# A change to a kernel

A Trainium2 kernel in raw Bass. Each change is traced through the code before it is run; then its result is given, and at the end why.

## The inputs

From the reference program:

~~~python
D_MODEL = 1024
BATCH = 1
SEQ = 512
DEPTH = 2
POOL_GROUPS = 4
POOL_WINDOWS = (2, 4, 8, 16)
POOL_WIDTH = 3 * D_MODEL // 8
POOL_GROUP_DIM = POOL_WIDTH // POOL_GROUPS
CONV_WIDTH = 3 * D_MODEL // 8
HEAD_DIM = 64
DIL_CONFIGS = ((128, 1), (512, 4), (2048, 16))
HEADS_PER_GROUP = 4
ATTN_HEADS = HEADS_PER_GROUP * len(DIL_CONFIGS)
ATTN_WIDTH = ATTN_HEADS * HEAD_DIM
ATTN_OUT_WIDTH = HEADS_PER_GROUP * HEAD_DIM
ROT_DIM = HEAD_DIM // 4
ROPE_THETA = 500000.0
QUERY_BLOCK = 128
N_BRANCHES = 3
IN_SPLITS = (POOL_WIDTH, CONV_WIDTH, CONV_WIDTH, CONV_WIDTH, ATTN_WIDTH, ATTN_WIDTH, ATTN_WIDTH, N_BRANCHES * D_MODEL)
IN_WIDTH = POOL_WIDTH + 3 * CONV_WIDTH + 3 * ATTN_WIDTH + N_BRANCHES * D_MODEL
MEM_LEN = 256
MEM_HEADS = 4
MEM_HEAD_DIM = D_MODEL // 8
MEM_WIDTH = MEM_HEADS * MEM_HEAD_DIM
D_FF = ((8 * D_MODEL // 3 + 127) // 128) * 128
CONV_K = 3
RMS_EPS = 1e-6
GRID_W = 64
CTX_LEN = 256
ROPE_THETA_2 = 10000.0
NORM_EPS = 1e-6
NEG_INF = -1e30
C_V = 64
def setup_inputs(seed=0):
    out = dict(first_inputs(seed))
    for name, value in second_inputs(seed + 1).items():
        if name != "x":
            out[name + "_2"] = value
    return out
def setup_inputs(seed=0):
    import zlib
    import numpy as np
    out = dict(_drawn_inputs(seed))
    spreads = {}
    factors = {'ada_b_2': 5.683,
     'norm_g_2': 3.206,
     'ab_sink_2': 64.0,
     'diff_lambda_2': 8.0,
     'diff_subln_g_2': 8.0,
     'mla_q_norm_g_2': 8.0,
     'mla_kv_norm_g_2': 7.593}
    for name, (base, spread) in spreads.items():
        noise = np.random.default_rng([zlib.crc32(name.encode()), seed]).standard_normal(out[name].shape)
        drawn = base * np.exp(spread * noise) if base else spread * noise
        out[name] = jnp.asarray(drawn.astype(out[name].dtype))
    for name, factor in factors.items():
        out[name] = (out[name] * factor).astype(out[name].dtype)
    return out
~~~

## The kernel

This version passes the check below. Parts that the changes do not touch are left out, as marked.

~~~python
from contextlib import ExitStack
import numpy as np
import concourse.bass as bass
from concourse import mybir
ALU = mybir.AluOpType
ACT = mybir.ActivationFunctionType
F32 = mybir.dt.float32
F32R = mybir.dt.float32r
BF16 = mybir.dt.bfloat16
I32 = mybir.dt.int32
AX_X = mybir.AxisListType.X
P = 128
D = 1024
KT = D // P
SEQ = 512
CTX = 256
TC = SEQ + CTX
DEPTH = 2
FF = 2816
FT = FF // P
FF_PARTS = ((0, 8), (8, 8), (16, 6))
POOL_W = (2, 4, 8, 16)
PG = 96
CW = 384
CT = CW // P
HD = 64
AW = 768
Q1 = 4 * CW
K1 = Q1 + AW
# ... lines 30 to 35 stand in the diff
C_HEADS, C_QL, C_KVL, C_ROPE = 16, 384, 256, 32
AC = 256
MH = 4
# ... lines 39 to 49 left out
class Counts:
    def __init__(self):
        self.here, self.outer = {}, {}
    def start(self, sem, value, view=""):
        self.here[(sem.name, view)] = value
    def next(self, sem, k=1, view=""):
        key = (sem.name, view)
# ... lines 57 to 65 stand in the diff
def two_blocks(nc, A, out):
    with ExitStack() as ctx:
        low = 16512
        high = 229368
        class Region:
            def __init__(self, at, end):
                self.at, self.end = at, end
            def __call__(self, name, shape, dt=F32):
                n = int(np.prod(shape[1:])) * (2 if dt == BF16 else 4)
                t = nc.alloc_sbuf_tensor_at(name, shape, dt, offset=self.at)
                self.at += -(-n // 32) * 32
                assert self.at <= self.end, (name, self.at, self.end)
# ... lines 78 to 86 stand in the diff
        rope_c = keep("rope_c", [P, SEQ])
        rope_s = keep("rope_s", [P, SEQ])
        perm = keep("perm", [P, P])
        ones = keep("ones", [P, P])
        ident = keep("ident", [P, P])
# ... lines 92 to 99 left out
        hh = keep("hh", [P, KT, TC], F32R)
        hl = keep("hl", [P, KT, TC], F32R)
# ... lines 102 to 112 left out
        bih = z("bih", [P, 9, SEQ], F32R)
# ... lines 114 to 123 left out
        mgh = z("mgh", [P, KT, SEQ], F32R)
        mgl = z("mgl", [P, KT, SEQ], F32R)
# ... lines 126 to 128 left out
        poh = z("poh", [P, 4, SEQ], F32R)
        pol = z("pol", [P, 4, SEQ], F32R)
# ... lines 131 to 140 left out
        ofh = z("ofh", [P, 4, SEQ], F32R)
        ofl = z("ofl", [P, 4, SEQ], F32R)
# ... lines 143 to 184 left out
        o3h = z("o3h", [P, KT, SEQ], F32R)
        o3l = z("o3l", [P, KT, SEQ], F32R)
# ... lines 187 to 190 left out
        acc = [ctx.enter_context(nc.psum_tensor(f"acc{i}", [P, 2, 512], F32)) for i in range(2)]
        pt = ctx.enter_context(nc.psum_tensor("pt", [P, 2, 512], F32))
        ob = [ctx.enter_context(nc.psum_tensor(f"ob{i}", [P, 512], F32)) for i in range(2)]
# ... lines 194 to 209 left out
        def sem(name):
            return ctx.enter_context(nc.semaphore(name))
        loaded = sem("loaded")
        mask_in = sem("mask_in")
        ctx_in = sem("ctx_in")
# ... lines 215 to 221 stand in the diff
        acc_free = [sem(f"acc_free{i}") for i in range(2)]
        pt_free = sem("pt_free")
# ... lines 224 to 233 left out
        h_ready = sem("h_ready")
# ... lines 235 to 246 left out
        merged_ready = sem("merged_ready")
        conv_ready = sem("conv_ready")
        silu_ready = sem("silu_ready")
        act_ready = sem("act_ready")
# ... lines 251 to 259 left out
        feat_done, feat_hi, feat_ready = sem("feat_done"), sem("feat_hi"), sem("feat_ready")
# ... lines 261 to 268 left out
        pe_past, dve_past = sem("pe_past"), sem("dve_past")
        def past(e, s):
            e.sem_inc(s, 1)
# ... lines 272 to 274 left out
            return ap.rearrange("p (b n) -> p b n", b=nb(T)[0])
# ... lines 276 to 298 stand in the diff
            c.turn("acc")
            c.next(slab_done)
        def mm3(e, o, wh, wl, xh, xl, first, last):
# ... lines 302 to 319 stand in the diff
        K8 = [(k, k, P) for k in range(KT)]
# ... lines 321 to 323 left out
        def give(e, sems):
            for s in sems:
                e.sem_inc(s, 1)
        def pe_stats(e, c, T):
            b, n = nb(T)
            e.wait_ge(pt_free, c.next(pt_free))
            for k in range(KT):
                e.wait_ge(sq_ready, c.next(sq_ready))
                for i in range(b):
                    mm = e.matmul(pt[:, i, 0:n], ones[:, :], sq[:, k % 2, i * n:i * n + n],
                                  start=k == 0, stop=k == KT - 1)
                mm.then_inc(sq_used, 1)
        def act_rstd(e, c, T, scale=1.0):
# ... lines 337 to 357 left out
        def dve_apply(e, c, src, hi, lo, tiles, segs):
            e.wait_ge(rstd_ready, c.next(rstd_ready))
            tiles = list(tiles)
# ... lines 361 to 365 left out
            for k in tiles:
                if k + 1 in tiles:
                    if k > tiles[0]:
                        e.wait_ge(h_ready, c.next(h_ready, len(segs)))
                    scaled(k + 1)
                for a, b, _, B in segs:
                    e.wait_ge(h_hi, c.next(h_hi))
                    if B is None:
                        e.tensor_tensor(lo[:, k, a:b], t2[:, k % 2, a:b], hi[:, k, a:b].bitcast(F32),
                                        ALU.subtract).then_inc(h_ready, 1)
                    else:
                        e.scalar_tensor_tensor(out=lo[:, k, a:b], in0=t2[:, k % 2, a:b], scalar=B(k),
                                               in1=hi[:, k, a:b].bitcast(F32), op0=ALU.add,
                                               op1=ALU.subtract).then_inc(h_ready, 1)
# ... lines 380 to 397 stand in the diff
            if last:
                e.memset(ysum[:, 0:T], 0.0).then_inc(dve_step, 1)
                e.wait_ge(dve_step, c.next(dve_step))
                past(e, dve_past)
            def body(e, i):
                for j in range(2):
                    if unit:
                        dve_unit(e, c, 0, j)
                    s = c.turn("slab")
                    ym = y[:, bass.ds(2 * i + j, 1), :].rearrange("p o (b n) -> p (o b) n", b=nb(T)[0])
                    e.wait_ge(slab_done, c.next(slab_done))
                    if first:
                        e.tensor_scalar(ym, p3(acc[s], T), 1.0, None, ALU.mult).then_inc(dve_step, 1)
                    else:
                        e.tensor_tensor(ym, p3(acc[s], T), ym, ALU.add).then_inc(dve_step, 1)
                    e.wait_ge(dve_step, c.next(dve_step))
                    e.sem_inc(acc_free[s], 1)
                    if last:
                        e.tensor_tensor(v3(sq[:, j, 0:T], T), ym, ym, ALU.mult).then_inc(dve_step, 1)
                        e.wait_ge(dve_step, c.next(dve_step))
                        e.tensor_tensor(ysum[:, 0:T], ysum[:, 0:T], sq[:, j, 0:T], ALU.add).then_inc(dve_step, 1)
                        e.wait_ge(dve_step, c.next(dve_step))
                if unit:
                    dve_unit_out(e, c, 0, unit[0], i + unit[1])
# ... lines 422 to 424 left out
        def pe_postnorm(e, c, T):
# ... lines 426 to 428 left out
            for i in range(b):
                mm = e.matmul(pt[:, i, 0:n], ones[:, :], ysum[:, i * n:i * n + n], start=True, stop=True)
# ... lines 431 to 449 left out
        def pe_tiles(e, c, tiles, kts, xh, xl, fresh=0, tail_w=None):
            take(e, c, acc_free + [pt_free] + ob_free)
            def post(j):
# ... lines 453 to 456 left out
                if t["kind"] == "rope":
                    M = t["M"]
# ... lines 459 to 468 left out
            for j in range(len(tiles) + 1):
                if j < len(tiles):
                    t = tiles[j]
                    slab(e, c, t["T"], t.get("xh", xh), t.get("xl", xl), t.get("kts", kts), M=t["M"],
                         fresh=fresh if j == 0 else 0, free=False, c0=t.get("c0", 0))
# ... lines 474 to 480 left out
            e.wait_ge(tile_ready, c.next(tile_ready, len(tiles) - out))
# ... lines 482 to 492 stand in the diff
                    t = tiles[j - 1]
                    T, M = t["T"], t["M"]
                    e.wait_ge(slab_done, done if j == N else done - 1)
                    if j >= 3:
                        e.wait_ge(tile_ready, c.next(tile_ready))
                    e.activation(v3(t2raw(j - 1)[0:M, 0:T], T), p3(acc[bank[j - 1]], T, M), ACT.Copy)\
                     .then_inc(raw_ready, 1)
                if j >= 2 and tiles[j - 2]["kind"] != "v":
                    t = tiles[j - 2]
                    e.wait_ge(sum_ready, c.next(sum_ready))
                    e.activation(t["hi"], t.get("arrange", same)(t2[0:t["R"], j % 2, 0:t["T"]]), ACT.Copy)\
                     .then_inc(tile_hi, 1)
            c.next(tile_ready, min(2, N))
# ... lines 506 to 522 left out
        def dve_sum(e, c, t, j):
            T, M = t["T"], t["M"]
# ... lines 525 to 550 left out
        def pe_attention(e, c, its):
            N = len(its)
            take(e, c, acc_free + [pt_free])
            for n in range(N + 2):
                if n < N:
                    t = its[n]
                    S = acc[n % 2][:, :, :].rearrange("p b n -> p (b n)")
# ... lines 558 to 582 left out
        def act_attention(e, c, its):
            N = len(its)
            for n in range(N + 2):
                if n < N:
# ... lines 587 to 590 left out
                    S = acc[s][:, :, :].rearrange("p b n -> p (b n)")[:, c0:c0 + w]
# ... lines 592 to 640 left out
        def pe_diff(e, c, its):
            N = len(its)
            take(e, c, acc_free + [pt_free])
            for n in range(N + 2):
                def scores(m):
                    if n:
                        e.wait_ge(map_ready, c.next(map_ready))
                    for q_hi, q_lo, k_hi, k_lo, c0 in its[n]["maps"][m]:
                        S = acc[m][:, :, :].rearrange("p b n -> p (b n)")
# ... lines 650 to 672 left out
        def act_diff(e, c, its):
            N = len(its)
            for n in range(N + 1):
                def exps(m):
# ... lines 677 to 681 left out
                    S = acc[m][:, :, :].rearrange("p b n -> p (b n)")[:, c0:c0 + w]
# ... lines 683 to 694 left out
        def dve_diff(e, c, its):
# ... lines 696 to 698 left out
            for n in range(N + 2):
                def maxima(m):
                    t, k = its[n], 2 * (n % 2) + m
                    S = acc[m][:, :, :].rearrange("p b n -> p (b n)")[:, t["c0"]:t["c0"] + len(t["v"]) * P]
# ... lines 703 to 735 left out
        def pe_features(e, c, src, nf, nt, normed=KT):
            take(e, c, [pt_free])
            for f in range(nf):
                if f >= normed:
                    e.wait_ge(heads_normed, c.next(heads_normed, nt))
                if f >= (2 if nt == 4 else 1):
                    e.wait_ge(feat_ready, c.next(feat_ready))
                for r in range(nt):
# ... lines 744 to 751 stand in the diff
                src = pt[:, f % 2, :] if nt == 4 else pt[:, :, 0:384]
                dst = hi[:, f, :] if nt == 4 else v3(hi[:, f, :], TC)
                e.activation(arrange(dst), (lambda a: a.rearrange("p (r i) -> p r i", r=4))(src) if arrange is not same else src,
                             ACT.Copy).then_inc(feat_hi, 1)
        def dve_features(e, c, hi, lo, nf, nt, arrange=same, normed=KT):
            for f in range(nf):
# ... lines 758 to 763 left out
                src = pt[:, f % 2, :] if nt == 4 else pt[:, :, 0:384]
                if arrange is not same:
                    src = src.rearrange("p (r i) -> p r i", r=4)
# ... lines 767 to 772 stand in the diff
                w = A["ada_w_2"][bass.ds(l, 1), h * 512:h * 512 + 512, bass.ds(u * AC, AC)]
                e.dma_start(adaw[:, 4 * h:4 * h + 4, :], w.rearrange("o (k p) m -> p (o k) m", p=P)).then_inc(ada_in[h], 16)
        def dve_unit(e, c, b, half=None):
            for k in range(KT) if half is None else range(4 * half, 4 * half + 4):
# ... lines 777 to 790 left out
        def pe_unit(e, c, b):
            e.wait_ge(ada_sums, c.next(ada_sums))
            past(e, pe_past)
            for j in range(AC // P):
                for s in range(2):
                    mm = e.matmul(ob[b][:, 2 * j + s:2 * j + s + 1], adap[:, b, s, j * P:j * P + P], edge[:, 4, 0:1],
                                  start=True, stop=True)
            mm.then_inc(ada_done, 1)
        def dve_unit_out(e, c, b, l, u):
# ... lines 800 to 804 left out
            past(e, dve_past)
        def unit_of(part, down):
            before = sum(n // 2 for _, n in FF_PARTS[:part + down]) + KT // 2 * part
            return 1 + before
# ... lines 809 to 831 stand in the diff
            for p, (_, n) in enumerate(FF_PARTS):
                def up(e, i):
                    if conv:
# ... lines 835 to 841 stand in the diff
                                if conv:
                                    e.activation(zf[:, j, PAD:], acc[s][:, 0, :], ACT.Copy).then_inc(act_step, 1)
# ... lines 844 to 846 left out
                                else:
                                    e.activation(v3(sq[:, j, 0:T], T), p3(acc[s], T), ACT.Silu).then_inc(act_step, 1)
# ... lines 849 to 853 left out
                        if conv:
                            e.wait_ge(conv_ready, c.next(conv_ready))
                            e.activation(sq[:, j, 0:T], t2[:, j, 0:T], ACT.Silu).then_inc(silu_ready, 1)
                turns(e, c, n // 2, up)
                def down(e, i):
# ... lines 859 to 873 stand in the diff
                e.memset(zf[:, :, 0:PAD], 0.0).then_inc(dve_step, 1)
                e.wait_ge(dve_step, c.next(dve_step))
                past(e, dve_past)
            for p, (u0, n) in enumerate(FF_PARTS):
# ... lines 878 to 918 left out
                def body(e, i):
                    for j in range(2):
                        u = (2 * i + j + u0) * P
                        load(e, c, [(0, P, rows_of(up, l, 0, KT, u))])
                        load(e, c, [(0, P, rows_of(up, l, 0, KT, u + FF))])
                turns(e, c, n // 2, body)
                sp_cols(e, c, down, l, n, u0 * P)
        def sp_cols(e, c, W, l, kt, k0=0):
            def body(e, i):
                for j in range(2):
                    load(e, c, [(0, P, rows_of(W, l, k0, kt, (2 * i + j) * P))])
# ... lines 930 to 932 left out
        def _(sp):
# ... lines 934 to 953 left out
            def layer(e, l):
# ... lines 955 to 968 left out
                def gates(e, m):
                    for br in range(3):
                        load(e, c, [(0, P, rows_of(w_in, l, 0, KT, m * P + (G1 + br * D)))])
                    load(e, c, [(0, PG, rows_of(A["w_branch_a"], l, 0, 4, m * P, rows=PG)),
                                (4, P, rows_of(A["w_branch_b"], l, 0, 3, m * P)),
                                (7, P, rows_of(A["w_branch_c"], l, 0, 2, m * P))])
# ... lines 975 to 983 left out
            ab = A["ab_w_in_2"]
# ... lines 985 to 991 left out
            sp.dma_start(sink[:, :], A["ab_sink_2"][0].partition_broadcast(P)).then_inc(mask_in, 16)
# ... lines 993 to 1003 stand in the diff
            sp_cols(sp, c, A["ab_w_out_2"], 0, KT)
            sp_ffn(sp, c, 0, A["ffn_w13_2"], A["ffn_w2_2"])
            w = A["mla_w_in_2"]
            for j in range(2):
                load(sp, c, [(0, P, rows_of(w, 0, 0, KT, j * P))])
# ... lines 1009 to 1014 left out
            def heads_c(e, i):
                for j in range(MH):
                    load(e, c, [(0, P, rows_of(A["mla_wq_b_2"], 0, 0, 3, (MH * i + j) * PG, PG))], PG)
                    load(e, c, [(0, P, rows_of(A["mla_wkv_b_2"], 0, 0, 2, (MH * i + j) * P))])
# ... lines 1019 to 1023 left out
                sp.dma_start(out[0, r * P:r * P + P, :], outb[:, r, :]).then_inc(stored, 16)
            sp.wait_ge(stored, 64)
# ... lines 1026 to 1066 stand in the diff
            def qk(hi, lo, g):
                return dict(kind="rope", M=P, R=P, T=SEQ, hi=by_res_view(hi[:, g, :]), lo=by_res_view(lo[:, g, :]),
                            arrange=by_residue)
            tok = [slice(r, SEQ, RES) for r in range(RES)]
            return ([qk(qh, ql, g) for g in range(3)] + [qk(kh, kl, g) for g in range(3)]
                    + [dict(kind="v", M=P, T=SEQ, n=P, r0=0, tok=tok, v=vt[:, g, :, :]) for g in range(3)])
# ... lines 1073 to 1086 left out
        def tiles_mem():
            ctx_cols = [slice(i * P, i * P + P) for i in range(2)]
            return ([dict(kind="plain", M=P, R=P, T=CTX, hi=kmh[:, a, :], lo=kml[:, a, :]) for a in range(4)]
                    + [dict(kind="v", M=P, T=CTX, n=P, r0=0, tok=ctx_cols, v=vm[:, a, :, :]) for a in range(4)]
                    + [dict(kind="plain", M=P, R=P, T=SEQ, hi=qmh[:, a, :], lo=qml[:, a, :]) for a in range(4)])
# ... lines 1092 to 1096 left out
        def tile_kg():
            return [dict(kind="rope", M=P, R=P, T=TC, hi=kgh[:, :], lo=kgl[:, :]),
                    dict(kind="v", M=P, T=TC, n=P, r0=0, tok=all_tok, v=vg[:, :, :])]
        def tiles_ab():
            return [dict(kind="rope", M=P, R=P, T=TC, hi=qgh[:, :], lo=qgl[:, :]),
                    dict(kind="rope", M=P, R=P, T=TC, hi=qdh[:, :], lo=qdl[:, :]),
                    dict(kind="rope", M=P, R=P, T=TC, hi=kdh[:, :], lo=kdl[:, :]),
                    dict(kind="v", M=P, T=TC, n=P, r0=0, tok=all_tok, v=vd[:, :, :])]
# ... lines 1105 to 1118 left out
        def its_diff(t):
            def keys(m, r):
                rs, cs = slice(m * HD, m * HD + HD), slice(r * P, r * P + P)
                parts = [(0, SEQ), (SEQ, TC)] if r < 4 else [(SEQ, TC)]
                return [(qdh[rs, cs], qdl[rs, cs], kdh[rs, a:b], kdl[rs, a:b], a) for a, b in parts]
            return [dict(maps=[keys(m, r) for m in range(2)], v=[vd[:, i, :] for i in range(0 if r < 4 else 4, 6)],
                         c0=0 if r < 4 else SEQ, scale=HD ** -0.5, dst=ot2[:, r, bass.ds(t * P + 512, P)])
                    for r in range(6)]
        def tile_kr():
            return [dict(kind="rope", M=PG, R=PG, T=TC, hi=kch[0:PG, 0, :], lo=kcl[0:PG, 0, :])]
        def tiles_c():
            out_ = []
            for j in range(MH):
                out_ += [dict(kind="rope", M=PG, R=PG, T=SEQ, hi=qch[0:PG, j, :], lo=qcl[0:PG, j, :],
                              kts=[(k, k, P) for k in range(3)]),
                         dict(kind="kv", M=P, R=HD, T=TC, n=HD, r0=HD, tok=all_tok, v=vc[:, j, :, :],
                              hi=kch[0:HD, j, :], lo=kcl[0:HD, j, :], kts=[(k, 3 + k, P) for k in range(2)])]
            return out_
# ... lines 1137 to 1142 left out
        K9 = [[(k, k, PG) for k in range(4)], [(k, k, P) for k in range(4, 7)], [(k, k, P) for k in range(7, 9)]]
        @block.tensor
        def _(pe):
            c = Counts()
            give(pe, acc_free + [pt_free] + ob_free)
# ... lines 1148 to 1154 stand in the diff
                    if k >= 2:
                        e.wait_ge(lt_out, c.next(lt_out))
                    for r in range(n):
                        tr = e.transpose(acc[k % 2][:, 0, r * P:r * P + P], src[:, r, k * P:k * P + P], ident[:, :])
# ... lines 1159 to 1163 left out
            for t, n in enumerate(PAR_ROWS):
# ... lines 1165 to 1167 left out
                pe.transpose(acc[t % 2][0:w, 0, 0:n], prow[0:n, t, 0:w], ident[0:n, 0:n]).then_inc(lt_done, 1)
# ... lines 1169 to 1179 left out
            give(pe, acc_free)
            def layer(e, l):
                pe_stats(e, c, TC)
                for g in range(4):
# ... lines 1184 to 1230 stand in the diff
                pe_postnorm(e, c, SEQ)
            turns(pe, c, DEPTH, layer)
            pe.wait_ge(cin_in, 16 * DEPTH)
# ... lines 1234 to 1236 left out
            pe_tiles(pe, c, tile_kg(), K8, hh, hl, fresh=2)
            def heads_ab(e, t):
                pe_tiles(e, c, tiles_ab(), K8, hh, hl)
                pe_attention(e, c, its_ab(t))
# ... lines 1241 to 1247 stand in the diff
            pe_postnorm(pe, c, TC)
            pe_stats(pe, c, TC)
            for j in range(5):
                slab(pe, c, SEQ if j < 3 else TC, hh, hl, K8, fresh=2 if j == 0 else 0)
# ... lines 1252 to 1258 stand in the diff
                pe_tiles(e, c, tiles_c(), None, lath, latl)
# ... lines 1260 to 1266 stand in the diff
            pe_postnorm(pe, c, SEQ)
            take(pe, c, acc_free)
            pe.wait_ge(x_ready, KT * (1 + 3 * DEPTH + 2 * DEPTH))
# ... lines 1270 to 1276 left out
        def _(act):
# ... lines 1278 to 1288 left out
            act.wait_ge(set_done, 2 + len(PAR_ROWS))
# ... lines 1290 to 1300 stand in the diff
                        e.wait_ge(pool_ready, c.next(pool_ready))
                    e.activation(ub[0:PG, g % 2, PAD:], acc[s][0:PG, 0, :], ACT.Copy).then_inc(act_step, 1)
# ... lines 1303 to 1305 left out
                    e.wait_ge(sum_ready, c.next(sum_ready))
# ... lines 1307 to 1313 stand in the diff
                        e.wait_ge(bi_ready, c.next(bi_ready))
                    e.activation(bxs[:, i % 2, :], acc[s][:, 0, :], ACT.Copy).then_inc(act_step, 1)
# ... lines 1316 to 1359 stand in the diff
                act_ffn(e, c, SEQ, True, l=l)
                act_postnorm(e, c, SEQ)
            turns(act, c, DEPTH, layer)
# ... lines 1363 to 1404 stand in the diff
            c = Counts()
            for s in (slab_done, tr_done, pv_done):
                c.start(s, 2)
            def turned(e, col0, n, signal):
                for k in range(KT):
                    e.wait_ge(lt_done, c.next(lt_done))
                    e.tensor_copy(xres[:, k, col0:col0 + n * P], acc[k % 2][:, 0, 0:n * P]).then_inc(signal, 1)
            dve.memset(small[:, 63:64], EPS).then_inc(dve_step, 1)
            dve.wait_ge(dve_step, c.next(dve_step))
            for t, n in enumerate(PAR_ROWS):
                w = PG if t == 5 else P
                dve.wait_ge(lt_done, c.next(lt_done))
                dve.tensor_copy(par[0:w, t, 0:n], acc[t % 2][0:w, 0, 0:n]).then_inc(set_done, 1)
# ... lines 1418 to 1438 left out
            def layer(e, l):
# ... lines 1440 to 1515 left out
                def gates(e, m):
                    c.turn("slab"), c.turn("slab"), c.turn("slab")
                    s = c.turn("slab")
                    c.next(slab_done, 3)
                    e.wait_ge(slab_done, c.next(slab_done))
                    e.wait_ge(gate_ready, c.next(gate_ready, 3))
                    for b, o in enumerate((acc[s][:, 0, :], acc[s][:, 1, :], pt[:, 0, :])):
                        e.tensor_tensor(PROD[b], o, GATE[b], ALU.mult).then_inc(dve_step, 1)
                    e.wait_ge(dve_step, c.next(dve_step, 3))
                    e.sem_inc(acc_free[s], 1)
                    e.sem_inc(pt_free, 1)
                    e.sem_inc(gates_used, 1)
                    for b in (1, 2):
                        e.tensor_tensor(PROD[0], PROD[0], PROD[b], ALU.add).then_inc(dve_step, 1)
                        e.wait_ge(dve_step, c.next(dve_step))
                    m_h = mgh[:, bass.ds(m, 1), :].rearrange("p o n -> p (o n)")
                    m_l = mgl[:, bass.ds(m, 1), :].rearrange("p o n -> p (o n)")
                    e.tensor_scalar(m_h, PROD[0], 1.0, None, ALU.mult).then_inc(dve_step, 1)
                    e.wait_ge(dve_step, c.next(dve_step))
                    e.tensor_tensor(m_l, PROD[0], m_h.bitcast(F32), ALU.subtract).then_inc(merged_ready, 1)
                    e.wait_ge(merged_ready, c.next(merged_ready))
# ... lines 1537 to 1621 left out
            def heads_c(e, i):
                dve_tiles(e, c, tiles_c())
                dve_attention(e, c, its_c(i))
# ... lines 1625 to 1681 left out
    half = mybir.dt.np(BF16)
# ... lines 1683 to 1696 left out
~~~

## The check

Each version is built for the chip and then run in the instruction-level simulator with its race detector on. The run must end, and the outputs must be finite and agree with the reference within bounds. A version can fail by a data race, a semaphore race, a deadlock, NaN or inf, wrong values, a read of memory that it has not written, or a refusal by the build. The simulator fills memory that was never written with NaN and refuses most reads of bytes that still belong to an earlier tile.

## Change 1, to the kernel above

~~~diff
--- before.py
+++ after.py
@@ -30,6 +30,7 @@
 V1 = K1 + AW
 G1 = V1 + AW
 RES = 4
+RING = 3
 MW = 512
 EPS = 1e-6
 PAD = 16
@@ -57,9 +58,11 @@
         self.here[key] = self.here.get(key, 0) + k
         return self.outer.get(key, 0) + self.here[key]
     def turn(self, what):
+        return self.count(what) % 2
+    def count(self, what):
         n = self.here.get(what, 0)
         self.here[what] = n + 1
-        return n % 2
+        return n
 def turns(e, c, n, body):
     for i in range(n):
         body(e, i)
@@ -78,9 +81,9 @@
                 return t
         keep = Region(low, high)
         xres = keep("xres", [P, KT, TC])
-        wraw = keep("wraw", [P, 2, 9, P])
-        whi = keep("whi", [P, 2, 9, P], F32R)
-        wlo = keep("wlo", [P, 2, 9, P], F32R)
+        wraw = nc.alloc_sbuf_tensor_at("wraw", [P, RING, 9, P], F32, offset=keep.at)
+        wlo = keep("wlo", [P, RING, 9, P], F32R)
+        whi = keep("whi", [P, RING, 9, P], F32R)
         par = keep("par", [P, 6, P])
         cur = keep("cur", [P, 136])
         cur2 = keep("cur2", [P, 2, 6, KT])
@@ -215,7 +218,7 @@
         cin_in = sem("cin_in")
         zone_free = sem("zone_free")
         stored = sem("stored")
-        landed = [sem(f"slab_landed{i}") for i in range(2)]
+        landed = [sem(f"slab_landed{i}") for i in range(RING)]
         hi_ready = sem("slab_hi_ready")
         lo_ready = sem("slab_lo_ready")
         slab_done = sem("slab_done")
@@ -276,23 +279,30 @@
         def p3(ps, T, M=P):
             b, n = nb(T)
             return ps[0:M, 0:b, 0:n]
-        def load(e, c, parts, width=P):
-            s = c.turn("slab")
-            e.wait_ge(lo_ready, c.next(lo_ready))
-            for k0, rows, src in parts:
-                n = src.shape[1]
-                e.dma_start(wraw[0:rows, s, k0:k0 + n, 0:width], src).then_inc(landed[s], 16)
+        slabs = []
+        def load(e, c, parts, width=P, cols=(0, 0, 0)):
+            n = len(slabs)
+            s = n % RING
+            slabs.append((max(k0 + src.shape[1] for k0, _, src in parts), len(parts)))
+            if n < RING:
+                e.wait_ge(lo_ready, n + 1)
+            else:
+                e.wait_ge(slab_done, 2 + n - RING + 1)
+            for (k0, rows, src), m in zip(parts, cols):
+                k = src.shape[1]
+                e.dma_start(wraw[0:rows, s, k0:k0 + k, m:m + width], src).then_inc(landed[s], 16)
         def rows_of(W, l, k0, n, col, width=P, rows=P):
             w = W[bass.ds(l, 1), k0:k0 + n * rows, bass.ds(col, width)]
             return w.rearrange("o (k p) m -> p (o k) m", p=rows)
-        def head(e, c, kt, dmas=1):
-            s = c.turn("slab")
-            e.wait_ge(landed[s], c.next(landed[s], 16 * dmas))
-            e.wait_ge(slab_done, c.next(slab_done, view="slot"))
-            e.activation(whi[:, s, 0:kt, :], wraw[:, s, 0:kt, :], ACT.Copy).then_inc(hi_ready, 1)
-        def tail(e, c, kt):
-            s = c.turn("slab")
-            e.wait_ge(hi_ready, c.next(hi_ready))
+        def head(e, c):
+            n = c.count("head")
+            if n < len(slabs):
+                s, (kt, dmas) = n % RING, slabs[n]
+                e.wait_ge(landed[s], c.next(landed[s], 16 * dmas))
+                e.activation(whi[:, s, 0:kt, :], wraw[:, s, 0:kt, :], ACT.Copy).then_inc(hi_ready, 1)
+        def tail(e, c, n, kt):
+            s = n % RING
+            e.wait_ge(hi_ready, n + 1)
             e.tensor_tensor(wlo[:, s, 0:kt, :], wraw[:, s, 0:kt, :],
                             whi[:, s, 0:kt, :].bitcast(F32), ALU.subtract).then_inc(lo_ready, 1)
         def passed(c):
@@ -302,18 +312,20 @@
             e.matmul(o, wh, xh, start=first, stop=False)
             e.matmul(o, wh, xl, start=False, stop=False)
             return e.matmul(o, wl, xh, start=False, stop=last)
-        def slab(e, c, T, xh, xl, kts, M=P, fresh=0, free=True, c0=0, w0=0):
-            s = c.turn("slab")
+        def slot(c):
+            return c.count("ring") % RING
+        def slab(e, c, T, xh, xl, kts, M=P, fresh=0, free=True, c0=0, w0=0, ready=h_ready):
+            w, s = slot(c), c.turn("slab")
             e.wait_ge(lo_ready, c.next(lo_ready))
             if free:
                 e.wait_ge(acc_free[s], c.next(acc_free[s]))
             b, n = nb(T)
             for j, (k, xk, rows) in enumerate(kts):
                 if fresh:
-                    e.wait_ge(h_ready, c.next(h_ready, fresh))
+                    e.wait_ge(ready, c.next(ready, fresh, view="slab"))
                 for i in range(b):
                     cols = slice(c0 + i * n, c0 + i * n + n)
-                    mm = mm3(e, acc[s][0:M, i, 0:n], whi[0:rows, s, k, w0:w0 + M], wlo[0:rows, s, k, w0:w0 + M],
+                    mm = mm3(e, acc[s][0:M, i, 0:n], whi[0:rows, w, k, w0:w0 + M], wlo[0:rows, w, k, w0:w0 + M],
                              xh[0:rows, xk, cols], xl[0:rows, xk, cols], j == 0, j == len(kts) - 1)
             mm.then_inc(slab_done, 1)
             return s
@@ -380,18 +392,18 @@
             e.wait_ge(h_ready, c.next(h_ready, 2 * len(segs)))
         def dve_prenorm(e, c, segs):
             dve_apply(e, c, xres, hh, hl, range(KT), segs)
-        def pe_linear_y(e, c, T, xh, xl, kt, unit=False):
+        def pe_linear_y(e, c, T, xh, xl, kt, ready, unit=False):
             kts = [(k, k, P) for k in range(kt)]
             def body(e, i):
-                for _ in range(2):
-                    slab(e, c, T, xh, xl, kts)
+                for j in range(2):
+                    slab(e, c, T, xh, xl, kts, fresh=1 if i + j == 0 else 0, ready=ready)
                 if unit:
                     pe_unit(e, c, 0)
             turns(e, c, KT // 2, body)
-        def act_linear_y(e, c, kt):
+        def act_linear_y(e, c):
             def body(e, i):
                 for _ in range(2):
-                    head(e, c, kt)
+                    head(e, c)
                     passed(c)
             turns(e, c, KT // 2, body)
         def dve_linear_y(e, c, T, y, first=True, last=True, unit=None):
@@ -482,11 +494,11 @@
             give(e, acc_free + [pt_free] + ob_free)
         def t2raw(j):
             return sq[:, j % 2, :]
-        def act_tiles(e, c, tiles, heads):
+        def act_tiles(e, c, tiles):
             N, bank = len(tiles), []
             for j in range(N + 2):
                 if j < N:
-                    head(e, c, *heads[j])
+                    head(e, c)
                     bank.append(c.turn("acc"))
                     done = c.next(slab_done)
                 if 1 <= j <= N:
@@ -744,8 +756,7 @@
                     o = pt[:, f % 2, r * P:r * P + P] if nt == 4 else pt[:, r // 3, r % 3 * P:r % 3 * P + P]
                     tr = e.transpose(o, src[:, r, f * P:f * P + P], ident[:, :])
                 tr.then_inc(feat_done, 1)
-            e.wait_ge(feat_ready, c.next(feat_ready, 2 if nt == 4 else 1))
-            give(e, [pt_free])
+            c.next(feat_ready, 2 if nt == 4 else 1)
         def act_features(e, c, hi, nf, nt, arrange=same):
             for f in range(nf):
                 e.wait_ge(feat_done, c.next(feat_done))
@@ -767,6 +778,8 @@
                 h = hi[:, f, :] if nt == 4 else v3(hi[:, f, :], TC)
                 l_ = lo[:, f, :] if nt == 4 else v3(lo[:, f, :], TC)
                 e.tensor_tensor(arrange(l_), src, arrange(h).bitcast(F32), ALU.subtract).then_inc(feat_ready, 1)
+            e.wait_ge(feat_ready, c.next(feat_ready, nf))
+            give(e, [pt_free])
         def act_unit(e, c, l, u):
             for h in range(2):
                 e.wait_ge(ada_used, c.next(ada_used))
@@ -809,23 +822,18 @@
         def pe_ffn(e, c, T, ah, al, fresh, units=False):
             for p, (_, n) in enumerate(FF_PARTS):
                 def up(e, i):
-                    for _ in range(4):
-                        slab(e, c, T, hh, hl, K8)
+                    for j in range(4):
+                        slab(e, c, T, hh, hl, K8, fresh=fresh if p + i + j == 0 else 0)
                     if units:
                         pe_unit(e, c, 0)
-                if p == 0:
-                    e.wait_ge(h_ready, c.next(h_ready, KT * fresh))
-                    past(e, pe_past)
                 if units and p == 0:
                     c.next(ada_sums)
                 turns(e, c, n // 2, up)
                 if units and p == 0:
                     c.next(ada_sums, -1)
                     pe_unit(e, c, 1)
-                e.wait_ge(act_ready, c.next(act_ready, n))
-                past(e, pe_past)
-                pe_linear_y(e, c, T, ah, al, n, units)
-        def act_ffn(e, c, T, conv, last=False, l=None):
+                pe_linear_y(e, c, T, ah, al, n, act_ready, units)
+        def act_ffn(e, c, T, conv, l=None):
             if conv:
                 act_unit(e, c, l, 0)
                 e.dma_start(cin[:, :, :], A["ctx_2"][0].rearrange("(r p) d -> p r d", p=P)).then_inc(cin_in, 16)
@@ -835,7 +843,7 @@
                         act_unit(e, c, l, i + unit_of(p, False))
                     for j in range(2):
                         for part in range(2):
-                            head(e, c, KT)
+                            head(e, c)
                             s = c.turn("acc")
                             if part == 0:
                                 e.wait_ge(slab_done, c.next(slab_done))
@@ -859,15 +867,9 @@
                     if conv:
                         act_unit(e, c, l, i + unit_of(p, True))
                     for _ in range(2):
-                        head(e, c, KT)
+                        head(e, c)
                         passed(c)
-                if last and p == len(FF_PARTS) - 1:
-                    turns(e, c, KT // 2 - 1, down)
-                    head(e, c, KT)
-                    passed(c)
-                    passed(c)
-                else:
-                    turns(e, c, KT // 2, down)
+                turns(e, c, KT // 2, down)
         def dve_ffn(e, c, T, y, ah, al, conv, l=None):
             if conv:
                 dve_unit(e, c, 1)
@@ -993,11 +995,7 @@
             sp.dma_start(subg[:, :], A["diff_subln_g_2"][0].partition_broadcast(P)).then_inc(mask_in, 16)
             sp.dma_start(lamv[:, :, :], A["diff_lambda_2"][0].partition_broadcast(P)).then_inc(mask_in, 16)
             def heads_ab(e, t):
-                s = c.turn("slab")
-                e.wait_ge(lo_ready, c.next(lo_ready))
-                for half in range(2):
-                    e.dma_start(wraw[:, s, 0:KT, half * HD:half * HD + HD],
-                                rows_of(ab, 0, 0, KT, t * HD + half * 256, HD)).then_inc(landed[s], 16)
+                load(e, c, [(0, P, rows_of(ab, 0, 0, KT, t * HD + half * 256, HD)) for half in range(2)], HD, (0, HD))
                 for col in (512, 1280, 1792):
                     load(e, c, [(0, P, rows_of(ab, 0, 0, KT, t * P + col))])
             turns(sp, c, 4, heads_ab)
@@ -1026,41 +1024,10 @@
         @block.gpsimd
         def _(pool):
             c = Counts()
-            for s in range(2):
+            for s in range(RING):
                 pool.memset(wraw[:, s, :, :], 0.0).then_inc(lo_ready, 1)
-            def cols(e, kt, n):
-                def body(e, i):
-                    for _ in range(2):
-                        tail(e, c, kt)
-                turns(e, c, n // 2, body)
-            def ffn(e):
-                for _, n in FF_PARTS:
-                    cols(e, KT, 2 * n)
-                    cols(e, n, KT)
-            def layer(e, l):
-                cols(e, KT, 4 + 9 - 1)
-                tail(e, c, KT)
-                tail(e, c, 4)
-                cols(e, KT, 18)
-                def gates(e, m):
-                    for _ in range(3):
-                        tail(e, c, KT)
-                    tail(e, c, 9)
-                turns(e, c, KT, gates)
-                cols(e, KT, 8 + 12)
-                cols(e, 4, KT)
-                ffn(e)
-            turns(pool, c, DEPTH, layer)
-            cols(pool, KT, 2 + 16 + KT)
-            ffn(pool)
-            cols(pool, KT, 6)
-            def heads_c(e, i):
-                for _ in range(MH):
-                    tail(e, c, 3)
-                    tail(e, c, 2)
-            turns(pool, c, C_HEADS // MH, heads_c)
-            cols(pool, KT, KT)
-            ffn(pool)
+            for n, (kt, _) in enumerate(slabs):
+                tail(pool, c, n, kt)
         def by_residue(ap):
             return ap.rearrange("p (i r) -> p r i", r=RES)
         def tiles_1(j):
@@ -1148,7 +1115,7 @@
             for s in (slab_done, sq_used, tr_done, pv_done, ada_used):
                 pe.sem_inc(s, 2)
             pe.sem_inc(gates_used, 1)
-            c.start(lo_ready, 2)
+            c.start(lo_ready, RING)
             def turn_tokens(e, src, n):
                 take(e, c, acc_free)
                 for k in range(KT):
@@ -1184,47 +1151,46 @@
                     slab(e, c, SEQ, hh, hl, K8, M=PG, fresh=2 if g == 0 else 0)
                 for i in range(3 * CT):
                     slab(e, c, SEQ, hh, hl, K8)
-                s = c.turn("slab")
+                ws, s = slot(c), c.turn("slab")
                 e.wait_ge(lo_ready, c.next(lo_ready))
                 take(e, c, [acc_free[s], pt_free])
                 e.wait_ge(pool_ready, c.next(pool_ready, 4))
                 for g in range(4):
                     o = (acc[s] if g < 2 else pt)[0:PG, g % 2, :]
-                    mm = mm3(e, o, whi[0:PG, s, g, 0:PG], wlo[0:PG, s, g, 0:PG], poh[0:PG, g, :], pol[0:PG, g, :],
+                    mm = mm3(e, o, whi[0:PG, ws, g, 0:PG], wlo[0:PG, ws, g, 0:PG], poh[0:PG, g, :], pol[0:PG, g, :],
                              True, True)
                 mm.then_inc(slab_done, 1)
                 for j in range(2):
                     pe_tiles(e, c, tiles_1(j), K8, hh, hl)
                     pe_attention(e, c, its_1(j))
                 pe_features(e, c, ot1, 2, 4)
+                c.next(feat_ready, 2, view="slab")
                 e.wait_ge(bi_ready, c.next(bi_ready, 4 + CT))
                 past(e, pe_past)
                 def gates(e, m):
                     for _ in range(3):
                         slab(e, c, SEQ, hh, hl, K8)
-                    s = c.turn("slab")
+                    ws, s = slot(c), c.turn("slab")
                     e.wait_ge(lo_ready, c.next(lo_ready))
                     take(e, c, [acc_free[s], pt_free])
                     for o, ks in zip((acc[s][:, 0, :], acc[s][:, 1, :], pt[:, 0, :]), K9):
                         for n, (k, _, rows) in enumerate(ks):
-                            mm = mm3(e, o, whi[0:rows, s, k, :], wlo[0:rows, s, k, :], bih[0:rows, k, :],
+                            mm = mm3(e, o, whi[0:rows, ws, k, :], wlo[0:rows, ws, k, :], bih[0:rows, k, :],
                                      bil[0:rows, k, :], n == 0, n == len(ks) - 1)
                     mm.then_inc(slab_done, 1)
                 turns(e, c, KT, gates)
-                e.wait_ge(merged_ready, c.next(merged_ready, KT))
-                past(e, pe_past)
-                pe_linear_y(e, c, SEQ, mgh, mgl, KT)
+                pe_linear_y(e, c, SEQ, mgh, mgl, KT, merged_ready)
                 pe_postnorm(e, c, SEQ)
                 pe_stats(e, c, SEQ)
                 for _ in range(KT):
-                    e.wait_ge(h_ready, c.next(h_ready))
+                    e.wait_ge(h_ready, c.next(h_ready, view="slab"))
                 tiles = tiles_mem()
                 for t in tiles[:8]:
                     t["c0"] = SEQ
                 pe_tiles(e, c, tiles, K8, hh, hl)
                 pe_attention(e, c, its_mem())
                 pe_features(e, c, otm, 4, 4)
-                pe_linear_y(e, c, SEQ, ofh, ofl, 4)
+                pe_linear_y(e, c, SEQ, ofh, ofl, 4, feat_ready)
                 pe_postnorm(e, c, SEQ)
                 pe_stats(e, c, SEQ)
                 pe_ffn(e, c, SEQ, act1h, act1l, 1, units=True)
@@ -1241,7 +1207,7 @@
                 pe_diff(e, c, its_diff(t))
             turns(pe, c, 4, heads_ab)
             pe_features(pe, c, ot2, KT, 6, normed=4)
-            pe_linear_y(pe, c, TC, hh, hl, KT)
+            pe_linear_y(pe, c, TC, hh, hl, KT, feat_ready)
             pe_postnorm(pe, c, TC)
             pe_stats(pe, c, TC)
             pe_ffn(pe, c, TC, acth, actl, 2)
@@ -1252,7 +1218,7 @@
                 if j in (2, 4):
                     pe_postnorm(pe, c, SEQ if j < 3 else TC)
             pe.wait_ge(ctx_in, 96)
-            pe.wait_ge(h_ready, c.next(h_ready, 5))
+            pe.wait_ge(h_ready, c.next(h_ready, 5, view="slab"))
             pe_tiles(pe, c, tile_kr(), K8, hh, hl)
             pe.wait_ge(kr_ready, 2 * (MH - 1))
             def heads_c(e, i):
@@ -1260,7 +1226,7 @@
                 pe_attention(e, c, its_c(i))
             turns(pe, c, C_HEADS // MH, heads_c)
             pe_features(pe, c, ot3, KT, 4)
-            pe_linear_y(pe, c, SEQ, o3h, o3l, KT)
+            pe_linear_y(pe, c, SEQ, o3h, o3l, KT, feat_ready)
             pe_postnorm(pe, c, SEQ)
             pe_stats(pe, c, SEQ)
             pe_ffn(pe, c, SEQ, act1h, act1l, 1)
@@ -1290,11 +1256,12 @@
             act.activation(rope_c[:, :], turn_n[:, :], ACT.Sin).then_inc(act_step, 1)
             act.wait_ge(act_step, c.next(act_step, 2))
             act.sem_inc(tables_ready, 1)
-            head(act, c, KT)
+            head(act, c)
+            head(act, c)
             def layer(e, l):
                 act_prenorm(e, c, TC, segs_a())
                 for g in range(4):
-                    head(e, c, KT)
+                    head(e, c)
                     s = c.turn("acc")
                     e.wait_ge(slab_done, c.next(slab_done))
                     if g >= 2:
@@ -1307,7 +1274,7 @@
                     e.activation(poh[0:PG, g, :], t2[0:PG, g % 2, 0:SEQ], ACT.Copy).then_inc(pool_hi, 1)
                 c.next(pool_ready, 2)
                 for i in range(CT):
-                    head(e, c, KT)
+                    head(e, c)
                     s = c.turn("acc")
                     e.wait_ge(slab_done, c.next(slab_done))
                     if i == 2:
@@ -1316,44 +1283,44 @@
                     e.wait_ge(act_step, c.next(act_step))
                     e.sem_inc(in_ready, 1)
                     e.sem_inc(acc_free[s], 1)
-                    head(e, c, KT)
+                    head(e, c)
                     passed(c)
-                    head(e, c, KT if i < 2 else 4)
+                    head(e, c)
                     passed(c)
                     e.wait_ge(sum_ready, c.next(sum_ready))
                     e.activation(bih[:, 4 + i, :], t2[:, i % 2, 0:SEQ], ACT.Copy).then_inc(bi_hi, 1)
                 c.next(bi_ready, 2)
-                head(e, c, KT)
+                head(e, c)
                 passed(c)
                 for g in range(4):
                     e.wait_ge(sum_ready, c.next(sum_ready))
                     e.activation(bih[0:PG, g, :], t2[0:PG, g % 2, 0:SEQ], ACT.Copy).then_inc(bi_hi, 1)
                 c.next(bi_ready, 4)
                 for j in range(2):
-                    act_tiles(e, c, tiles_1(j), [(KT,)] * 9)
+                    act_tiles(e, c, tiles_1(j))
                     act_attention(e, c, its_1(j))
                 act_features(e, c, bih[:, 7:9, :], 2, 4, by_residue)
                 def gates(e, m):
                     e.wait_ge(gates_used, c.next(gates_used))
                     for b in range(3):
-                        head(e, c, *((KT,) if b < 2 else (9, 3)))
+                        head(e, c)
                         s = c.turn("acc")
                         e.wait_ge(slab_done, c.next(slab_done))
                         e.activation(GATE[b], acc[s][:, 0, :], ACT.Sigmoid).then_inc(act_step, 1)
                         e.wait_ge(act_step, c.next(act_step))
                         e.sem_inc(gate_ready, 1)
                         e.sem_inc(acc_free[s], 1)
-                    head(e, c, KT)
+                    head(e, c)
                     passed(c)
                 turns(e, c, KT, gates)
-                act_linear_y(e, c, KT)
+                act_linear_y(e, c)
                 act_postnorm(e, c, SEQ)
                 act_prenorm(e, c, SEQ, segs_m())
-                act_tiles(e, c, tiles_mem(), [(KT,)] * 11 + [(4,)])
+                act_tiles(e, c, tiles_mem())
                 act_attention(e, c, its_mem())
                 act_features(e, c, ofh, 4, 4)
                 for i in range(KT):
-                    head(e, c, 4 if i < KT - 1 else KT)
+                    head(e, c)
                     passed(c)
                 act_postnorm(e, c, SEQ)
                 act_prenorm(e, c, SEQ, segs_f())
@@ -1363,42 +1330,41 @@
             act.wait_ge(lam_in, 1)
             act.activation(small[:, 46:48], small[:, 44:46], ACT.Exp).then_inc(lam_out, 1)
             act_prenorm(act, c, TC, segs_2(0))
-            act_tiles(act, c, tile_kg(), [(KT,), (KT, 2)])
-            def turn_ab(e, t, last):
-                act_tiles(e, c, tiles_ab(), [(KT,)] * 3 + [(KT,) if last else (KT, 2)])
+            act_tiles(act, c, tile_kg())
+            def turn_ab(e, t):
+                act_tiles(e, c, tiles_ab())
                 act_attention(e, c, its_ab(t))
                 act_diff(e, c, its_diff(t))
-            turns(act, c, 3, lambda e, t: turn_ab(e, t, False))
-            turn_ab(act, 3, True)
+            turns(act, c, 4, turn_ab)
             act.wait_ge(ss_ready, 1)
             act.activation(hss[:, :], hss[:, :], ACT.Ln, bias=small[:, 63:64], scale=1.0 / P).then_inc(act_step, 1)
             act.wait_ge(act_step, c.next(act_step))
             act.activation(hss[:, :], hss[:, :], ACT.Exp, scale=-0.5).then_inc(subn_ready, 1)
             act_features(act, c, hh, KT, 6)
-            act_linear_y(act, c, KT)
+            act_linear_y(act, c)
             act_postnorm(act, c, TC)
             act_prenorm(act, c, TC, segs_2(3))
             act_ffn(act, c, TC, False)
             act_postnorm(act, c, TC)
             act_prenorm(act, c, TC, segs_2(0))
             for j in range(5):
-                head(act, c, KT)
+                head(act, c)
                 passed(c)
                 if j in (2, 4):
                     T = SEQ if j < 3 else TC
                     act.wait_ge(ystat_done, c.next(ystat_done))
                     act_rstd(act, c, T, D / (C_QL if j < 3 else C_KVL))
                     act_apply(act, c, lath, range(3) if j < 3 else range(3, 5), segs_lat(T))
-            act_tiles(act, c, tile_kr(), [(3,)])
+            act_tiles(act, c, tile_kr())
             def heads_c(e, i):
-                act_tiles(e, c, tiles_c(), [(2,), (3,)] * (MH - 1) + [(2,), (KT,)])
+                act_tiles(e, c, tiles_c())
                 act_attention(e, c, its_c(i))
             turns(act, c, C_HEADS // MH, heads_c)
             act_features(act, c, o3h, KT, 4)
-            act_linear_y(act, c, KT)
+            act_linear_y(act, c)
             act_postnorm(act, c, SEQ)
             act_prenorm(act, c, SEQ, segs_2(3)[:1])
-            act_ffn(act, c, SEQ, False, last=True)
+            act_ffn(act, c, SEQ, False)
             act_postnorm(act, c, SEQ)
         @block.vector
         def _(dve):
~~~

### Trace

1. Hunks in order.
 - `RING = 3`.
 - `Counts.count` is added, and `turn` becomes its value mod 2.
 - `wraw` goes at `keep.at` without advancing it. `wlo` takes the same bytes, `whi` follows, and each has 3 slots.
 - `landed` has 3 semaphores.
 - `load` records `slabs` and waits on `slab_done`. `head` and `tail` take their sizes from `slabs`.
 - `slab` gains the ring slot `w` and a `ready` semaphore counted under view "slab".
 - `pe_linear_y` takes `ready`, and `act_linear_y` loses its size.
 - `act_tiles` loses `heads`.
 - `pe_features` drops its last wait and `give`, and `dve_features` gains both.
 - `pe_ffn` moves its `h_ready` and `act_ready` waits into slabs. `act_ffn` loses `last`.
 - `heads_ab` loads through `load`.
 - Pool becomes one loop over `slabs`.
 - PE starts `lo_ready` at RING, and its two hand-written slabs use `ws`.
 - ACT issues two heads before the layers.

2. Space. Before: three tensors of 2·9·128·4 = 9216 bytes, 27648 in all. After: `wlo` and `whi` at 3·9·128·4 = 13824 each, also 27648. `wraw` ends exactly where `wlo` ends. Later offsets do not move.

3. Trace order. `slabs` is filled by the sync body and read by Pool and ACT. The sync body stands before `@block.gpsimd`, then tensor, then ACT. `turns` is a plain Python loop, so every load is appended before `enumerate(slabs)` and before `if n < len(slabs)`. If the list were empty, both would emit nothing; the printed order closes that.

4. Is a slot of `wraw` overwritten while `wlo` in the same bytes is still read?
 - Load 0 waits `lo_ready >= 1`, load 2 waits 3; the three memsets supply these. Tail 0 follows the memsets on Pool, so it cannot stand in for one.
 - Load 3 waits `slab_done >= 2 + 3 - 3 + 1 = 3`. PE puts in 2, and slab 0 makes 3.
 - Load 50 waits 50, which slab 47 supplies.
 - Slab n-3 done implies its tail (`lo_ready` wait on PE) and its head (`hi_ready` before the tail). All users of the slot precede the new DMA.

5. Head n writes `whi[n % 3]` without the old `slab_done` wait. It waits `landed[s]`, whose DMA was issued after SP saw slab n-3 done. That chain orders the old reads of `whi` before the new write. Each `landed[s]` has one slab in flight, and the wait is for 16 times its DMA count; for an `ab` half pair that is 32. The Trainium skill asks for one semaphore per slot in flight, which holds.

6. Tail: `tensor_tensor(wlo[...], wraw[...], whi..., subtract)` works in place on GpSimd, all in SBUF, at identical positions. It waits `hi_ready >= n + 1`, so the head has read `wraw` first. Consecutive tails work in different slots, `n % RING`, so they exchange nothing. PE then waits `lo_ready >= 3 + n + 1`: three memsets plus tails 0 to n.

7. Stale contents. A 96-wide load leaves columns 96 to 127 with an earlier residual instead of raw weight. These bytes were zeroed at the start and are finite after that. `M=PG` and `whi[0:rows...]` skip them in the printed consumers. Heads and tails cover all columns for `max(k0 + n)`: for the three-part gate load 0+4, 4+3, 7+2 give 9, matching the removed `(9, 3)`. `zip(parts, cols)` would cut a list longer than three, but every removed head named at most 3 DMAs.

8. Does ACT, now two heads ahead, block itself? While handling slab n it issues head n+2, needing load n+2 and so slab n-1 done. The old head n+1 waited `slab_done >= n+2`, which is also slab n-1 done. So the PE dependence is unchanged. At the end the guard skips the two surplus heads, replacing the `last` branch.

9. Stage boundaries need SP to reach one load further. At the end of the layers ACT now needs load N+1 before `act_postnorm`. If SP waited between loads N and N+1 for something ACT supplies later, this would hang. Lines 985 to 991 are left out, so that cannot be fully decided. For the `mla` stage the printed `for j in range(2)` puts two loads straight after `sp_ffn`, exactly the two now needed. For head N+2, the earlier place at slab N and the old one at slab N+1 have no ACT instruction between them (`head`, `passed`, or `head` first at j=1), so nothing new is withheld.

10. SP's lambda load: `act.wait_ge(lam_in, 1)` precedes the first `ab` tiles. The `lamv` DMA stands before `heads_ab` on SP. Any loads up to N+1 ahead of it wait at most for slab N-2, a layer slab. No cycle.

11. PE slots. `slot(c)` is called once in `slab` and once in each hand-written slab, in consumption order, so PE's ring index equals the load index mod 3. The accumulator choice still uses `turn("slab")` mod 2, in step with ACT and DVE.

12. `h_ready` counts. All printed PE uses (`slab`, the memory stage's eight waits, the latent 5) now use view "slab". FFN's first slab waits `fresh` per k, total 8·fresh, the removed amount. `dve_apply` increments tile by tile, segment by segment, after `h_hi`, so count k·fresh covers both halves of tile k.

13. `merged_ready` and `act_ready`. The first output slab waits one increment per k. `merged_ready` rises once per m after `m_h` and `m_l`, so tile k is written by its wait. `act_ready` totals n per part, as before; its increments stand in left-out lines. Slab 0 now takes its accumulator before the last tiles are ready. Those tiles come from earlier slabs' accumulators, already issued, so holding this one starves nothing. The removed `past` calls are bare increments; no printed line waits on `pe_past`.

14. Features. In `pe_features`, for nf=4 PE waits twice and counts 2 more: 4 in the plain view. View "slab" gets 2 skipped after `ot1`, then 4 from `otm`: 6 per layer, equal to the increments. With six row tiles, 7 waits plus 1 is 8, and the linear's 8 match.

15. After `ot1`, PE no longer waits `feat_ready` before reading `bih[7:9]`. Is that read unordered? Gate 0 runs `take(e, c, [acc_free[s], pt_free])` before its branch matmuls. DVE gives that `pt_free` only after `feat_ready` for both tiles. The removed PE `give` is replaced by exactly one DVE `give`, so the count matches. DVE's wait is completion of its own subtract, which reads the high part ACT wrote, so PSUM `pt` is also quiet before reuse. Lines 758 to 763 hold the `feat_hi` wait unseen.

16. Weighing. No printed line yields a certain fault. The riskiest new access is the DMA into `wraw` over `wlo`; `e.wait_ge(slab_done, 2 + n - RING + 1)` closes it. The remaining doubt is a hang at the unseen SP lines of step 9, with DVE's unseen `feat_ready` count second. The forecast is a pass.

Verdict before the run: it passes the check (chance of passing: 83 in 100).

### Result

The version read memory that it had not written, or went out of bounds.

~~~text
RuntimeError: Attempt to read data for sbuf tensor wraw_50 (id: 7) accessed memory that's potentially conflicting with
  - wlo_51 (line 78, 
~~~

## Trying a fix

The cut message refuses a read through `wraw_50` (id 7) of bytes held by `wlo_51`; line 78 belongs to `wlo_51`, likely its allocation. `head` reads all 128 partitions and columns of `0:kt`, but a DMA rewrites only its parts. The gate load gives k 0 to 3 only PG = 96 rows, and `load(..., PG)` writes 96 columns. The rest was last written by `wlo` in the slot's previous tail. The new `wraw` allocation over `wlo` sets this off; step 7 saw the columns but judged finite contents enough. `tail` repeats the slip. Each part must be converted only where it landed. Writing through one shared handle could mix plain and rounded producers of matmul operands; a third region would undo the overlay.

~~~diff
--- before.py
+++ after.py
@@ -222,4 +222,5 @@
         hi_ready = sem("slab_hi_ready")
         lo_ready = sem("slab_lo_ready")
+        lo_part = sem("slab_lo_part")
         slab_done = sem("slab_done")
         acc_free = [sem(f"acc_free{i}") for i in range(2)]
@@ -284,12 +285,12 @@
             n = len(slabs)
             s = n % RING
-            slabs.append((max(k0 + src.shape[1] for k0, _, src in parts), len(parts)))
+            pieces = [(k0, k0 + src.shape[1], rows, m, m + width) for (k0, rows, src), m in zip(parts, cols)]
+            slabs.append(pieces)
             if n < RING:
                 e.wait_ge(lo_ready, n + 1)
             else:
                 e.wait_ge(slab_done, 2 + n - RING + 1)
-            for (k0, rows, src), m in zip(parts, cols):
-                k = src.shape[1]
-                e.dma_start(wraw[0:rows, s, k0:k0 + k, m:m + width], src).then_inc(landed[s], 16)
+            for (k0, k1, rows, m0, m1), (_, _, src) in zip(pieces, parts):
+                e.dma_start(wraw[0:rows, s, k0:k1, m0:m1], src).then_inc(landed[s], 16)
         def rows_of(W, l, k0, n, col, width=P, rows=P):
             w = W[bass.ds(l, 1), k0:k0 + n * rows, bass.ds(col, width)]
@@ -298,12 +299,19 @@
             n = c.count("head")
             if n < len(slabs):
-                s, (kt, dmas) = n % RING, slabs[n]
-                e.wait_ge(landed[s], c.next(landed[s], 16 * dmas))
-                e.activation(whi[:, s, 0:kt, :], wraw[:, s, 0:kt, :], ACT.Copy).then_inc(hi_ready, 1)
-        def tail(e, c, n, kt):
+                s, pieces = n % RING, slabs[n]
+                e.wait_ge(landed[s], c.next(landed[s], 16 * len(pieces)))
+                for k0, k1, rows, m0, m1 in pieces:
+                    e.activation(whi[0:rows, s, k0:k1, m0:m1], wraw[0:rows, s, k0:k1, m0:m1],
+                                 ACT.Copy).then_inc(hi_ready, 1)
+        def tail(e, c, n, pieces):
             s = n % RING
-            e.wait_ge(hi_ready, n + 1)
-            e.tensor_tensor(wlo[:, s, 0:kt, :], wraw[:, s, 0:kt, :],
-                            whi[:, s, 0:kt, :].bitcast(F32), ALU.subtract).then_inc(lo_ready, 1)
+            e.wait_ge(hi_ready, c.next(hi_ready, len(pieces)))
+            for i, (k0, k1, rows, m0, m1) in enumerate(pieces):
+                final = i == len(pieces) - 1
+                if final and i:
+                    e.wait_ge(lo_part, c.next(lo_part, i))
+                e.tensor_tensor(wlo[0:rows, s, k0:k1, m0:m1], wraw[0:rows, s, k0:k1, m0:m1],
+                                whi[0:rows, s, k0:k1, m0:m1].bitcast(F32),
+                                ALU.subtract).then_inc(lo_ready if final else lo_part, 1)
         def passed(c):
             c.turn("acc")
@@ -1027,6 +1035,6 @@
             for s in range(RING):
                 pool.memset(wraw[:, s, :, :], 0.0).then_inc(lo_ready, 1)
-            for n, (kt, _) in enumerate(slabs):
-                tail(pool, c, n, kt)
+            for n, pieces in enumerate(slabs):
+                tail(pool, c, n, pieces)
         def by_residue(ap):
             return ap.rearrange("p (i r) -> p r i", r=RES)
~~~

Every head and tail now reads only bytes its own DMA wrote through `wraw`. `hi_ready` counts parts; `lo_ready` still rises once per slab, after the `lo_part` wait, so PE's counts hold. SBUF use is unchanged and one semaphore is added. The printed consumers stay within `PG` rows or columns. Unseen narrow loads might feed wider consumers, and an ordering fault or the hang doubted in step 9 may have been hidden. A pass is more likely than not. Chance of passing: 70 in 100.

The patched version passed the check.

The run confirms that limiting head and tail to each loaded part removes the refused read and that no second fault shows; the patched version was not run on a chip. The patch cures the reads and keeps the ring and the overlay. It gives up the single head and tail instruction: the gate branch slab takes three of each, the `ab` half pair two, with a `lo_part` wait on Pool. The `wraw` memsets now only supply `lo_ready` counts. The try's "in the slot's previous tail" is too narrow: the `wlo` write may lie further back. In `heads_c`, a 96-wide slab of three tiles can follow a slab of two in its slot, and that slab's tail did not write tile 2.

## Why change 1 failed

The deciding rule is the check's own: most reads of bytes that still belong to another tile are refused, whatever the value and whether or not anything uses the result. Before the change `wraw` and `wlo` had separate bytes, so what a partial load left behind had been written through `wraw` itself.

By the code only the checker objects: the stale bytes are finite and ordered by `slab_done`, and the printed matmuls take only `0:rows`, with `M` columns in `slab`. A chip was not run.

The trace in hindsight. Step 7 reached the place and closed it wrongly. It accepted the residual because "These bytes were zeroed at the start and are finite after that". It tested whether a matmul consumes those bytes, not whether the head may read them through `wraw` when `wlo` wrote them last.

Setting `(0, PG, rows_of(A["w_branch_a"], ...))` beside `wraw[:, s, 0:kt, :]` would have shown it. Step 7 also named only columns; partitions 96 to 127 of the branch slab are in the same state.

Step 16 ranked the DMA over `wlo` as the riskiest access; that one is ordered, and the read after it was the fault. Its "No printed line yields a certain fault" was false, since the gate load and the head's full-extent read are both printed. The hang doubted in step 9 did not appear in the patched version, which keeps the two leading heads.

To carry over. When a change overlays two named buffers, compare each read's full extent in rows and columns with what was last written under that same name. Read as `head` reads them, finite, unused leftovers still fail a checker that tracks which tile owns the bytes.
